# A change to a kernel

A Trainium2 kernel in Tile. Each change is traced through the code before it is run; then its result is given, and at the end why.

## The inputs

From the reference program:

~~~python
D_MODEL = 1024
BATCH = 1
SEQ = 512
DEPTH = 2
MEM_LEN = 256
HEAD_DIM = 64
N_SB_HEADS = 8
N_FOX_HEADS = 8
N_MEM_HEADS = 4
MEM_HEAD_DIM = 128
SB_W = N_SB_HEADS * HEAD_DIM
FOX_W = N_FOX_HEADS * HEAD_DIM
MEM_W = N_MEM_HEADS * MEM_HEAD_DIM
N_BRANCH = 3
IN_W = 3 * SB_W + 3 * FOX_W + N_FOX_HEADS + MEM_W
D_FF = ((8 * D_MODEL // 3 + 127) // 128) * 128
Q_BLOCK = 128
RMS_EPS = 1e-6
kernel_name = 'hybrid_sb_fox_mem_macaron'
_drawn_inputs = setup_inputs
def setup_inputs(seed: int = 0) -> dict:
    key = jax.random.key(seed)
    ks = jax.random.split(key, 32)
    L = DEPTH
    def w(k, shape, fan_in):
        return jax.random.normal(k, shape, jnp.float32) * (fan_in ** -0.5)
    def gain(k, shape):
        return 1.0 + 0.05 * jax.random.normal(k, shape, jnp.float32)
    return {
        'x': jax.random.normal(ks[0], (BATCH, SEQ, D_MODEL), jnp.float32),
        'mem': jax.random.normal(ks[1], (BATCH, MEM_LEN, D_MODEL), jnp.float32),
        'ffn1_pre_g': gain(ks[2], (L, D_MODEL)),
        'ffn1_post_g': gain(ks[3], (L, D_MODEL)),
        'ffn1_w_gate': w(ks[4], (L, D_MODEL, D_FF), D_MODEL),
        'ffn1_w_up': w(ks[5], (L, D_MODEL, D_FF), D_MODEL),
        'ffn1_w_down': w(ks[6], (L, D_FF, D_MODEL), D_FF),
        'mix_pre_g': gain(ks[7], (L, D_MODEL)),
        'mix_post_g': gain(ks[8], (L, D_MODEL)),
        'w_in': w(ks[9], (L, D_MODEL, IN_W), D_MODEL),
        'b_forget': 2.0 + 0.5 * jax.random.normal(ks[10], (L, N_FOX_HEADS), jnp.float32),
        'mem_norm_g': gain(ks[11], (D_MODEL,)),
        'w_mem_kv': w(ks[12], (L, D_MODEL, 2 * MEM_W), D_MODEL),
        'w_gate': w(ks[13], (L, D_MODEL, N_BRANCH * D_MODEL), D_MODEL),
        'b_gate': 0.02 * jax.random.normal(ks[14], (L, N_BRANCH * D_MODEL), jnp.float32),
        'w_br_sb': w(ks[15], (L, SB_W, D_MODEL), SB_W),
        'w_br_fox': w(ks[16], (L, FOX_W, D_MODEL), FOX_W),
        'w_br_mem': w(ks[17], (L, MEM_W, D_MODEL), MEM_W),
        'w_out': w(ks[18], (L, D_MODEL, D_MODEL), D_MODEL),
        'ffn2_pre_g': gain(ks[19], (L, D_MODEL)),
        'ffn2_post_g': gain(ks[20], (L, D_MODEL)),
        'ffn2_w_gate': w(ks[21], (L, D_MODEL, D_FF), D_MODEL),
        'ffn2_w_up': w(ks[22], (L, D_MODEL, D_FF), D_MODEL),
        'ffn2_w_down': w(ks[23], (L, D_FF, D_MODEL), D_FF),
    }
def setup_inputs(seed=0):
    import zlib
    import numpy as np
    out = dict(_drawn_inputs(seed))
    spreads = {}
    factors = {'mem_norm_g': 5.854, 'b_gate': 7.169}
    for name, (base, spread) in spreads.items():
        noise = np.random.default_rng([zlib.crc32(name.encode()), seed]).standard_normal(out[name].shape)
        drawn = base * np.exp(spread * noise) if base else spread * noise
        out[name] = __import__('jax').numpy.asarray(drawn.astype(out[name].dtype))
    for name, factor in factors.items():
        out[name] = (out[name] * factor).astype(out[name].dtype)
    return out
~~~

## The kernel

This version passes the check below. Parts that the changes do not touch are left out, as marked.

~~~python
import itertools
from contextlib import ExitStack, contextmanager
import concourse.bass as bass
import concourse.tile as tile
from concourse import mybir
from concourse.masks import make_identity
from concourse._compat import with_exitstack
F32 = mybir.dt.float32
F32R = mybir.dt.float32r
BF16 = mybir.dt.bfloat16
AF = mybir.ActivationFunctionType
ALU = mybir.AluOpType
AX = mybir.AxisListType
PSUM = bass.MemoryType.PSUM
P = 128
# ... lines 16 to 45 left out
):
    nc = tc.nc
    _, S, D = x.shape
    M = mem.shape[1]
    L = w_in.shape[0]
    NT = S // P
    ND = D // P
    MT = M // P
# ... lines 54 to 58 left out
    NF = 22
    FC = 8
    NC = 2
    TRI = (0, 512, 896, 1152)
    TRIW = 1280
    QLO = (0, 128, 256, 256)
    cst = ctx.enter_context(tc.tile_pool(name="cst", bufs=1))
    sb = ctx.enter_context(tc.tile_pool(name="sb", bufs=1))
# ... lines 67 to 78 left out
    def tmp(name):
        return sb.tile([P, S], F32, tag="f32t", bufs=6, name=name)
    BUFS = {"u": 2, "v": 6, "q": 2, "k": 2, "o": 8, "tri": 2, "raw": 4, "rs": 2, "cs": 1, "wh": 4, "wl": 4, "f": 4}
    def stile(shape, tag, name, dt=F32R):
        return sb.tile(shape, dt, tag=tag, bufs=BUFS[tag], name=name)
    def blk(tag, name):
        return stile([P, 2, S], tag, name)
    def pbank(tag, name):
        return ps.tile([P, S], F32, tag=tag, bufs=4, name=name)
    gain_srcs = (ffn1_pre_g, ffn1_post_g, mix_pre_g, mix_post_g, ffn2_pre_g, ffn2_post_g)
    memg = cst.tile([P, ND], F32, name="memg")
# ... lines 90 to 92 left out
    def vectors():
        vecs, n = tmp("vecs"), L * 3 * ND
        nc.gpsimd.dma_start(vecs[0:ND, 0:P], mem_norm_g.rearrange("(d p) -> d p", p=P))
        nc.gpsimd.dma_start(vecs[0:n, P:2 * P], b_gate.rearrange("l (d p) -> (l d) p", p=P))
        yield 0.0
        pt = pbank("z", "vecs_t")
        nc.tensor.transpose(pt[:, 0:ND], vecs[0:ND, 0:P], ident[0:ND, 0:ND])
        nc.tensor.transpose(pt[:, P:P + n], vecs[0:n, P:2 * P], ident[0:n, 0:n])
        nc.scalar.copy(memg[:], pt[:, 0:ND])
        bias = pt[:, P:P + n].rearrange("p (l d) -> p l d", l=L)
        nc.scalar.mul(hbgate[:], bias, 0.5)
        yield 0.2
# ... lines 105 to 134 left out
        at = next(k for k in reversed(range(len(traced))) if traced[k] is mark or traced[k].name == mark.name) + 1
# ... lines 136 to 143 left out
    HALVES = (slice(0, S // 2), slice(S // 2, S))
    FULL = slice(0, S)
    def split(h_ap, l_ap, src, scale=None, later=False):
        if scale is None:
            both = [nc.scalar.copy(h_ap, src)]
            make = lambda: nc.vector.tensor_tensor(l_ap, src, h_ap.bitcast(F32), ALU.subtract)
        else:
            both = [nc.scalar.activation(h_ap, src, AF.Copy, scale=scale)]
            make = lambda: nc.vector.scalar_tensor_tensor(l_ap, src, scale, h_ap.bitcast(F32), ALU.mult, ALU.subtract)
        if later:
            return make
        both.append(make())
        if Q.pinned:
            for ins in both:
                tc.keep_in_program_order(ins)
    def mm3(pt, lh, ll, rh, rl, start, stop, free=False):
        nc.tensor.matmul(pt, lh, rh, start=start, stop=False, skip_group_check=free)
        nc.tensor.matmul(pt, lh, rl, start=False, stop=False, skip_group_check=free)
        nc.tensor.matmul(pt, ll, rh, start=False, stop=stop, skip_group_check=free)
    def gemm(pt, units, m, act, order=None, part=slice(None)):
        tiles = [(un, k) for un in units for k in range(un.nk)]
        order = order or range(len(tiles))
# ... lines 166 to 175 left out
    PE_US = 1 / 2370.0
    class Unit:
        def __init__(self, src, k0, nk, c0, ncol, name, scale=None):
            self.tags, self.place = ("wh", "wl"), "raw"
            self.src, self.k0, self.nk, self.c0, self.ncol, self.name, self.scale = src, k0, nk, c0, ncol, name, scale
            self.h = self.raw = None
        def waits(self):
# ... lines 183 to 185 left out
        def fetch(self):
            if not self.waits():
# ... lines 188 to 211 left out
    class GateUnit(Unit):
        def __init__(self, br, dp, name, ready):
            super().__init__(gsave[br, :, dp // 2], 0, 2, dp % 2 * S, S, name)
            self.ready = ready
        def waits(self):
            return self.raw is None and self.h is None and self.ready()
        def fetch(self):
            if not self.waits():
                return
            Q.fetched += 1
            self.raw = stile([P, 2, S], "raw", "ga_" + self.name, F32)
            nc.sync.dma_start(self.raw[:], self.src[:, :, self.c0:self.c0 + S].rearrange("i p x -> p i x"))
        def load(self):
            self.fetch()
            self.h = self.raw
# ... lines 227 to 235 stand in the diff
            self.lent = False
            if twin is not None:
                twin.lent = True
# ... lines 239 to 245 stand in the diff
            issue = nc.gpsimd if how else nc.sync
            return issue.dma_start(dst, src[r:r + self.nk * P, c:c + self.ncol].rearrange("(k p) c -> p k c", p=P), **how)
        def fetch(self):
# ... lines 249 to 251 left out
            if self.n in self.SUMS:
                i, one, two = self.SUMS[self.n]
# ... lines 254 to 259 stand in the diff
                self.block(self.raw[:], self.BLOCKS[self.n])
        def load(self):
# ... lines 262 to 264 left out
            if self.twin is not None:
                self.raw = self.twin.raw
            if self.n in self.SUMS:
# ... lines 268 to 274 stand in the diff
            if self.raw is not None and not self.lent:
# ... lines 276 to 278 left out
    class Keep:
        def __init__(self, make):
            self.make, self.got = make, {}
        def get(self, *key):
# ... lines 283 to 300 stand in the diff
        banks = [pbank(tag, f"{name}_{e}") for e in range(len(parts))]
        for pt, part in zip(banks, parts):
            nc.scalar.copy(pt[:], part)
        return banks
# ... lines 305 to 331 left out
    def wpair(src, ktiles, c0, name, scale=None):
        return [Unit(src, k, min(4, ktiles - k), c0, 256, f"{name}_{k}", scale) for k in range(0, ktiles, 4)]
    class Queue:
        AHEAD = 4
        def __init__(self):
            self.jobs, self.at, self.gen, self.hold = [], 0, None, False
            self.chains, self.t = [], 0.0
            self.fetched = 0
            self.pinned = False
            self.since = 0.0
        def add(self, units, run, ready=None):
            self.jobs.append((units, run, ready))
            return len(self.jobs)
# ... lines 345 to 379 left out
        def fetch_ahead(self):
            for units, _, _ in self.jobs[self.at:]:
                for un in units:
                    if un.waits():
# ... lines 384 to 386 left out
        def until(self, n):
            while self.at < n and self.step(n) is not None:
                pass
# ... lines 390 to 393 left out
        def spawn(self, chain, after=0.0):
            self.chains.append([self.t + after, chain])
        def weave(self, chain, limit, must=0):
# ... lines 397 to 416 left out
    Q = Queue()
    hT = []
    hsave = nc.dram_tensor("hsave", (NT, P, D), F32, kind="Internal").ap()
    gsave = nc.dram_tensor("gsave", (3, 2, 2, P, D), F32, kind="Internal").ap()
    mn_saved = nc.dram_tensor("mn_saved", (2, P, ND, M), F32, kind="Internal").ap()
    HF = (slice(0, S), slice(S, D))
    FULL_D = slice(0, D)
    def new_h(name):
        hT[:] = [stile([P, D], "o", f"h{name}_{t}", F32) for t in range(NT)]
    assert D == 32 * 32
    RS = -16.0
    def rstd(st, a, b=None, pre=None):
# ... lines 429 to 438 left out
        nc.scalar.activation(y, y, AF.Exp, scale=-0.5)
        nc.vector.scalar_tensor_tensor(w, m, y, y, ALU.mult, ALU.mult)
# ... lines 441 to 455 stand in the diff
                i, l = self.g_pre
                for row, c in zip(rows, HF):
                    nc.scalar.dma_start(row, gain_srcs[i][l:l + 1, c])
                self.gq = stile([P, D], self.tag, "gq" + self.name, F32)
# ... lines 460 to 475 stand in the diff
                self.us = [stile([P, 4, 2, S], "u", f"us_{self.name}_{i}") for i in range(2)]
        def result(self, t, hf, src):
            sq = tmp(f"sq{self.name}_{t}_{hf}")
            self.squared(src, self.sf[t], hf, sq[:])
            self.scaled(self.fs[t][:, HF[hf]], src, hf)
        def last_part(self, t, hf, c, pt, i):
# ... lines 482 to 488 stand in the diff
                return
# ... lines 490 to 503 left out
        def normed(self, t, parts=(FULL_D,)):
# ... lines 505 to 507 left out
        def turned(self, t):
            self.alloc()
            ts_ = slice(t * P, (t + 1) * P)
            for hf in range(2):
# ... lines 512 to 515 left out
                split(self.us[hf][:, :, 0, ts_], self.us[hf][:, :, 1, ts_],
                      pt[:].rearrange("p (e q) -> p e q", e=4), scale=RS)
            self.done.add(t)
# ... lines 519 to 539 stand in the diff
            s = tmp(f"s{name}_{f}")
# ... lines 541 to 550 stand in the diff
                hr[i] = stile([P, 2, S], HR[i], f"hr{name}_{i}", F32)
# ... lines 552 to 613 left out
        def feature_major(f, of=(0, 1)):
            for i in of:
                u = st.pop(("hid", f, i))
                for b in range(2):
# ... lines 618 to 627 left out
                        continue
# ... lines 629 to 647 stand in the diff
            if src.name != "x":
# ... lines 649 to 685 left out
        def plain(f, ug, uu):
# ... lines 687 to 696 left out
            pu = [pbank("mm", f"pu{name}_{f + m}") for m in range(2)]
# ... lines 698 to 700 left out
        def both(uns, pts):
            for un in uns:
                for k in range(un.nk):
                    kk = un.k0 + k
                    for m, pt in enumerate(pts):
# ... lines 706 to 727 stand in the diff
                elif n == 3:
# ... lines 729 to 731 left out
                elif n == 5:
# ... lines 733 to 780 stand in the diff
            for job in later:
                Q.add(*job)
            later.clear()
        def some(n):
            for one in itertools.islice(todo, n):
                Q.add(*one)
# ... lines 787 to 796 left out
        todo = turns(TG[0])
        if halves:
            start, after = next(todo), None
# ... lines 800 to 802 left out
            Q.add([], lambda: halved(EARLY, ug, uu, 1), src.ready(range(NT)))
# ... lines 804 to 812 stand in the diff
            un.tags = place
# ... lines 814 to 854 stand in the diff
        AFTER = {(0, 0): ((0, 1),), (0, 1): ((1, 1),), (1, 1): ((2, 1), (3, 1)), (2, 1): ((2, 0),), (2, 0): ((3, 0),)}
        banks = {}
        def seed(hf, ts):
            for t, b in AFTER.get((ts[0], hf), ()) if carry else ():
                parts = HALVES if halves(b, t) else (FULL,)
# ... lines 860 to 864 left out
        def tiles(uns, hf, ts, done=None):
            seeded = (ts[0], hf) in banks
            pts = [banks.pop((t, hf))[0] if seeded else pbank("mm", f"p{name}_{hf}_{t}") for t in ts]
# ... lines 868 to 900 left out
        uns = [[Unit(w, k, 2, hf * S, S, f"{name}_{i}_{k}") for k in range(0, ktiles, 2)] for i, hf in enumerate((0, 1, 0))]
# ... lines 902 to 920 left out
    def mem_squares():
        for t in range(MT):
            raw, ss = stile([P, D], "rs", f"mst{t}", F32), mem_rstd[:, t]
            nc.sync.dma_start(raw[:], mem[0, t * P:(t + 1) * P, :])
            nc.scalar.activation(raw[:], raw[:], AF.Square, accum_out=ss[:, 0:1])
    def mem_rates():
        a, b = (mem_rstd[:, :, i] for i in range(2))
        nc.vector.tensor_scalar(a, a, 1.0 / D, EPS, ALU.mult, ALU.add)
        nc.scalar.activation(b, a, AF.Ln)
        nc.scalar.activation(b, b, AF.Exp, scale=-0.5)
        nc.vector.tensor_tensor(a, a, b, ALU.mult)
# ... lines 932 to 970 stand in the diff
            kt = stile([P, 2, 2, M], "v", f"mk{l}_{c}")
            pt = pbank("mm", f"pmk{l}_{c}")
            for m in range(2):
                for un1 in un:
                    for k in range(un1.nk):
                        kk, cols = un1.k0 + k, slice(m * P, (m + 1) * P)
# ... lines 977 to 983 left out
        def values(un):
            if un[0].k0 == 0:
                pvs.extend(pbank("mm", f"pmv{l}_{t}") for t in range(MT))
            for un1 in un:
                for t, pt in enumerate(pvs):
                    yield from vproj(un1, mact, t, pt)
            if un[0].k0 > 0:
                for t, pt in enumerate(pvs):
                    vs.append(stile([P, 2, S], "v", f"mv{l}_{t}"))
                    split(vs[t][:, 0], vs[t][:, 1], pt[:])
        for c in range(2):
            un = wpair(w_mem_kv[l], ND, c * 256, f"mk{l}_{c}")
# ... lines 996 to 1002 stand in the diff
            kk = un.k0 + k
# ... lines 1004 to 1007 left out
        t = stile([P, 1 + 2 * TRIW // P, P], "tri", name)
        nc.gpsimd.memset(t[:, 0].bitcast(F32), 0.0)
        return t
    def tri_part(t, part, kt, lo=0):
# ... lines 1012 to 1016 left out
        r, rl, _ = HEAD_ROWS[j]
# ... lines 1018 to 1028 left out
        tri = tri_tile("pt" + name)
# ... lines 1030 to 1035 left out
    def stick_head(q, k, value, j, ot, name, ahead):
# ... lines 1037 to 1039 left out
        rest = [stile([P, 2, S], "rs", f"a{name}_{x}", F32) for x in range(2)]
        for x, (rows, pz) in enumerate(zip(banks, pzs)):
# ... lines 1042 to 1060 left out
        yield ("wait", W_SB0)
        wt = transposed(ptile, name)
        yield ("pe", 1.1)
        yield ("wait", W_SB1)
# ... lines 1065 to 1067 left out
        r, ro, _ = HEAD_ROWS[j]
        rs_ = slice(ro.start, min(ro.stop, 104))
        qk = stile([P, 2, S], "rs", "qk" + name)
# ... lines 1071 to 1075 left out
    def fox_head(q, k, value, j, qk, ot, name, ahead):
        rc = slice(0, 104 if j == 0 else P)
        ptile, stats = {}, sb.tile([P, NT, 2], F32, tag="st", bufs=2, name="st" + name)
# ... lines 1079 to 1098 left out
        yield ("wait", W_FX0)
        tri = transposed(ptile, name)
        yield ("pe", 1.1)
        yield ("wait", W_FX1)
        attend(pbank("mm", "pv" + name), j, value, tri, ot, name)
        yield ("pe", 1.2)
    def mem_head(q, ks, vs, hd, outs, name):
        scale = P ** -0.5
        pts = []
# ... lines 1108 to 1129 left out
        yield ("wait", W_MM0)
        tri = stile([P, 2, MT * S], "tri", "pt" + name)
# ... lines 1132 to 1139 left out
        yield ("wait", W_MM1)
# ... lines 1141 to 1154 left out
    SETS = (0, 1, 2)
    FOX = (2, 3, 0, 1)
    def forget_cumsum(l, fl, holder):
        pt = pbank("mm", f"pfl{l}")
# ... lines 1159 to 1163 left out
        nc.scalar.activation(a, a, AF.Exp, scale=-1.0)
# ... lines 1165 to 1167 left out
        cs = stile([P, S], "cs", f"cs{l}")
        nc.gpsimd.memset(cs[:].bitcast(F32), 0.0)
        nc.scalar.copy(cs[0:NH], b)
        nc.vector.tensor_tensor(cs[32:32 + NH], b, cs[0:NH].bitcast(F32), ALU.subtract)
# ... lines 1172 to 1178 stand in the diff
            for m in range(2):
                i = 2 * c + m
# ... lines 1181 to 1261 left out
                t = stile([P, 2, 4, S // 2], "tri", f"ag{l}_{n}")
# ... lines 1263 to 1269 left out
        def settle(br, i, j, banks=None):
# ... lines 1271 to 1323 left out
        def merge(br, w_br, dp, early=0, tag="mm"):
# ... lines 1325 to 1334 left out
            def run():
# ... lines 1336 to 1338 left out
                for m in range(2):
# ... lines 1340 to 1349 left out
                    if br == 1:
                        mt = blk("v" if d < 4 else "qk"[d % 2], f"ms{l}_{d}")
                        split(mt[:, 0], mt[:, 1], md)
                        st["ms"].append(mt)
            if early:
# ... lines 1355 to 1370 stand in the diff
            yield from q_mem(c, un)
# ... lines 1372 to 1396 left out
        for i, (br, _) in enumerate(heads):
# ... lines 1398 to 1415 left out
        def reload():
            dst.begin()
            new_h(f"m{l}")
            for i in range(NT):
                nc.sync.dma_start(hT[i][:], hsave[i])
        down(w_out[l], ND, lambda k, c=FULL: list_act(st["ms"])(k, c), lambda t, hf, pt, last: pt, f"wo{l}", dst, marks, reload)
        def run():
            Q.until(marks["tri"])
            st["o", 2] = []
            def mems():
# ... lines 1426 to 1428 left out
                def part(g):
                    for kind, us_ in g:
                        yield (kind, us_)
                        if kind == "wait":
# ... lines 1433 to 1435 left out
                for i in range(NMH):
# ... lines 1437 to 1439 left out
                    for kind, us_ in gen:
                        if kind == "wait" and i + 1 == NMH:
# ... lines 1442 to 1460 left out
            def causal(n):
# ... lines 1462 to 1467 left out
                for kind, us_ in begun.pop(n, None) or head_of(n):
# ... lines 1469 to 1478 left out
                    if kind == "wait" and steps == 2 and n == 0:
# ... lines 1480 to 1488 left out
    LAYERS = range(L)
# ... lines 1490 to 1498 stand in the diff
    def begin():
        sub = subs[0]
        new_h("x")
        Q.hold = True
        nc.sync.dma_start(hT[0][:], x[0, 0:P, :])
        warm(6)
        sub.gains(quick=True)
        nc.sync.dma_start(hT[1][:], x[0, P:2 * P, :])
        ug = Q.jobs[0][0][:4]
        for un in ug[2:]:
            un.place = "v"
        for un in ug[:2]:
            un.fetch()
        nc.sync.dma_start(hT[2][:], x[0, 2 * P:3 * P, :])
        for un in ug[2:]:
# ... lines 1514 to 1518 left out
        def turn(t, hf):
            ts_ = slice(t * P, (t + 1) * P)
            pt = pbank("z", f"utx_{t}_{hf}")
            for e in range(4):
                d = 4 * hf + e
                nc.tensor.transpose(pt[:, e * P:(e + 1) * P], sub.fs[t][:, d * P:(d + 1) * P], ident[:])
            lows[t, hf] = split(sub.us[hf][:, :, 0, ts_], sub.us[hf][:, :, 1, ts_],
                                pt[:].rearrange("p (e q) -> p e q", e=4), scale=RS, later=True)
# ... lines 1527 to 1563 left out
        for t, us_ in ((2, 8.0), (3, 3.2)):
            yield ("wait", us_)
# ... lines 1566 to 1571 left out
    nc.vector.memset(wsb[:, 0:S], 0.0)
# ... lines 1573 to 1594 stand in the diff
        'mix_pre_g', 'mix_post_g', 'w_in', 'b_forget', 'mem_norm_g', 'w_mem_kv', 'w_gate', 'b_gate',
        'w_br_sb', 'w_br_fox', 'w_br_mem', 'w_out',
        'ffn2_pre_g', 'ffn2_post_g', 'ffn2_w_gate', 'ffn2_w_up', 'ffn2_w_down']
def kernel(**inputs):
# ... lines 1599 to 1603 left out
    for name in _INS:
        a = _np.ascontiguousarray(inputs[name])
        arrays[f"in_{name}_dram"] = a
        args.append(nc.dram_tensor(f"in_{name}_dram", a.shape, mybir.dt.from_np(a.dtype), kind="ExternalInput").ap())
    args.append(nc.dram_tensor("out_0_dram", (1, 512, 1024), F32, kind="ExternalOutput").ap())
# ... lines 1609 to 1612 left out
~~~

## The check

Each version is built for the chip and then run in the instruction-level simulator with its race detector on. The run must end, and the outputs must be finite and agree with the reference within bounds. A version can fail by a data race, a semaphore race, a deadlock, NaN or inf, wrong values, a read of memory that it has not written, or a refusal by the build. The simulator fills memory that was never written with NaN and refuses most reads of bytes that still belong to an earlier tile. Tile gives a tile its slot at its first write; tiles of one tag take their slots in the order in which the code first writes them, while other ready work may be reordered; a deadlock over slots is found when the kernel is built.

## Change 1, to the kernel above

~~~diff
--- before.py
+++ after.py
@@ -227,9 +227,10 @@
         def gate(self, m):
             return self.h[:, :, HALVES[m]]
     class BlockUnit(Unit):
-        BLOCKS = {0: (0, 0), 3: (1, 1), 1: (1, 0), 6: (1, 0)}
+        BLOCKS = {0: (0, 0), 3: (1, 1), 4: (1, 1), 1: (1, 0), 6: (1, 0)}
         SUMS = {2: (0, (0, 1), (0, 0)), 5: (1, (1, 1), (0, 1))}
-        def __init__(self, n, src, rows, k0, nk, ncol, keep, name, pair=None, behind=None, twin=None):
+        def __init__(self, n, src, rows, k0, nk, ncol, keep, name, pair=None, behind=None, twin=None, adds=False):
+            self.adds = adds
             super().__init__(src, k0, nk, 0, ncol, name)
             self.n, self.rows, self.keep, self.fetched = n, rows, keep, False
             self.pair, self.behind, self.twin = pair, behind, twin
@@ -239,7 +240,7 @@
         def waits(self):
             return not self.fetched and (self.behind is None or self.behind.h is not None)
         def ring(self):
-            return self.n in self.BLOCKS and self.twin is None
+            return self.n in self.BLOCKS and self.twin is None and not self.adds
         def block(self, dst, b, **how):
             r = (b[0] * self.rows + self.k0) * P
             src, c = (self.src, b[1] * self.ncol) if self.pair is None else (self.pair[b[1]], self.c0)
@@ -254,6 +255,8 @@
                 t = self.keep.get(i, self.k0)
                 tc.keep_in_program_order(self.block(t, one))
                 tc.keep_in_program_order(self.block(t, two, accum_op=ALU.add))
+            if self.adds:
+                self.block(self.keep.get(0, self.k0), self.BLOCKS[self.n], accum_op=ALU.add)
             if self.ring():
                 Q.fetched += 1
                 self.raw = stile([P, self.nk, self.ncol], "raw", "raw_" + self.name, F32)
@@ -268,7 +271,8 @@
                 src = self.keep.get(self.SUMS[self.n][0], self.k0)
             elif self.n in (3, 6):
                 src = self.keep.get(0, self.k0)
-                nc.vector.tensor_tensor(src, src, self.raw[:], ALU.add)
+                if not self.adds:
+                    nc.vector.tensor_tensor(src, src, self.raw[:], ALU.add)
             else:
                 src = self.raw[:]
             self.split_from(src)
@@ -283,18 +287,22 @@
             if key not in self.got:
                 self.got[key] = self.make(*key)
             return self.got[key]
-    def block_units(order, keep, rows, nm, src, before, pair=None, c0=0):
+    def block_units(order, keep, rows, nm, src, before, pair=None, c0=0, at=0, share=True):
         made = {}
         for n in order:
             for k in range(0, rows, 2):
-                behind, twin = None, None
+                behind, twin, adds = None, None, not share and n in (3, 6)
+                if adds:
+                    behind = made[2 if n == 3 else 3, k]
                 if n in (2, 5):
-                    behind = made[n // 2 * 2 - 2 + n // 5, k] if before is None else before[4 if n == 2 else 5, k]
-                if n == 4 or n == 6 and order.index(1) == 5:
+                    behind = made[n // 2 * 2 - 2 + n // 5, k] if before is None else before(n, k)
+                if share and (n == 4 or n == 6 and order.index(1) == 5):
                     twin = made[n - 1 if n == 4 else 1, k]
-                made[n, k] = BlockUnit(n, src, rows, k, 2, S, keep, f"{nm}_{n}_{k}", pair, behind, twin)
-                made[n, k].c0 = c0
-        return made, [(n, [made[n, k] for k in range(0, rows, 2)]) for n in order]
+                made[n, k] = un = BlockUnit(n, src, rows, k, min(2, rows), S, keep, f"{nm}_{n}_{k}", pair, behind, twin, adds)
+                un.c0, un.at = c0, at + k
+        return made, {n: [made[n, k] for k in range(0, rows, 2)] for n in order}
+    def following(made):
+        return None if made is None else lambda n, k: made[4 if n == 2 else 5, k]
     SUM = (0, 1, 2, 0, 2, 0, 0)
     TO = ((0, 0), (0, 0), (1, 1), (0, 1), (0, 1), (1, 1), (1, 0))
     def seeds(tag, name, parts):
@@ -441,15 +449,15 @@
         nc.vector.scalar_tensor_tensor(y, w, -3.0, y, ALU.add, ALU.mult)
         return y
     class Sub:
-        def __init__(self, name, g_post, g_pre, half, tag, slack=0.0):
-            self.slack = slack
+        def __init__(self, name, g_post, g_pre, half, tag, waits=None, sign=(1.0, 1.0)):
+            self.waits, self.sign, self.after = waits or [(W_H, u + n) for u, n in zip(W_U, W_N)], sign, 0
             self.name, self.g_post, self.g_pre, self.half, self.tag = name, g_post, g_pre, half, tag
             self.done, self.us = set(), []
         def ready(self, tiles):
             return lambda: self.done.issuperset(tiles)
         def begin(self):
             self.fs = [stile([P, D], "f", f"f{self.name}_{t}", F32) for t in range(NT)]
-        def gains(self, quick=False):
+        def gains(self, quick=False, parts=("gp", "gq")):
             if quick:
                 ones, rows = tmp("ones")[0:1, 0:P], [tmp(f"grow{hf}")[0:1] for hf in range(2)]
                 nc.vector.memset(ones, 1.0)
@@ -460,16 +468,18 @@
                 self.spread = [pbank("mm", f"gq{self.name}_{hf}") for hf in range(2)]
                 for pt, row in zip(self.spread, rows):
                     tc.keep_in_program_order(nc.tensor.matmul(pt[:], ones, row, start=True, stop=True))
-            if self.g_post is not None:
+            if "gp" in parts and self.g_post is not None:
                 self.gp = gain_row(*self.g_post, self.tag, "gp" + self.name)
-            if self.g_pre is not None and not quick:
+            if "gq" in parts and self.g_pre is not None and not quick:
                 self.gq = gain_row(*self.g_pre, self.tag, "gq" + self.name)
+            if "gp" not in parts:
+                return
             self.sf, self.sh = ([sb.tile([P, 6], F32, tag="ns" + x, bufs=NT, name=f"n{x}{self.name}_{t}")
                                  for t in range(NT)] for x in "fh")
         def squared(self, src, st, a, junk):
             nc.scalar.activation(junk, src, AF.Square, accum_out=st[:, a:a + 1])
         def scaled(self, dst, src, hf):
-            c = RS * (0.5 if self.half else 1.0)
+            c = RS * (0.5 if self.half else 1.0) * self.sign[hf]
             nc.vector.scalar_tensor_tensor(dst, src, c, self.gp[:, HF[hf]], ALU.mult, ALU.mult)
         def alloc(self):
             if not self.us:
@@ -482,7 +492,7 @@
             f, h, st = self.fs[t], hT[t], self.sf[t]
             s, fc = tmp(f"fe{i}"), f[:, HF[hf]][:, c]
             self.squared(pt, st, 2 * i, s[:, S // 2:])
-            nc.vector.scalar_tensor_tensor(fc, pt, RS * (0.5 if self.half else 1.0), self.gp[:, HF[hf]][:, c],
+            nc.vector.scalar_tensor_tensor(fc, pt, RS * (0.5 if self.half else 1.0) * self.sign[hf], self.gp[:, HF[hf]][:, c],
                                            ALU.mult, ALU.mult)
             if i == 0:
                 nc.vector.tensor_scalar(st[:, 1:2], st[:, 0:1], st[:, 1:2], D * EPS, ALU.add, ALU.add)
@@ -519,21 +529,24 @@
         def chain(self, t):
             self.residual(t)
             if self.g_pre is not None:
-                yield ("wait", W_H)
+                yield ("wait", self.waits[t][0])
                 self.normed(t)
-                yield ("wait", W_U[t] + self.slack + (W_N[t] if self.slack == 0.0 else 0.0))
+                yield ("wait", self.waits[t][1])
+                Q.until(self.after)
                 self.turned(t)
                 yield ("pe", 0.9)
     W_H, W_U = 4.8, (8.0, 7.0, 7.0, 5.7)
     W_N = (0.0, 0.0, 3.0, 2.0)
+    W_A = ((4.8, 14.0), (4.8, 14.5), (5.5, 11.0), (7.5, 11.0))
+    W_C = ((4.8, 14.0), (4.8, 14.5), (4.8, 8.5), (6.0, 9.0))
     TG = (0, 4, 8, 12, 16)
     EARLY = NF - 2
     HR = 8 * ("o",)
     ORDER = (0, 2, 3, 4, 5, 1, 6)
     FIRST = (0, 1, 2, 3, 4, 5, 6)
-    def ffn(l, src, wg, wu, wd, dst, name, spare, aside=None):
-        hid, st = {}, {}
-        hr = {}
+    LAST = (0, 2, 1, 3, 4, 5, 6)
+    def ffn(l, src, wg, wu, wd, dst, name, spare, aside=(), final=None):
+        st, hr = {}, {}
         halves = src.name == "x"
         act = lambda k, c=FULL: quad_act(src.us)(k, c)
         def silu(f, pg):
@@ -541,10 +554,9 @@
             nc.scalar.activation(s[:], pg[:], AF.Silu)
             return s
         def hidden(f, s, pu):
-            nc.vector.tensor_tensor(s[:], pu[:], s[:], ALU.mult)
-            t = blk("q", f"hid{name}_{f}")
-            hid[f] = t[:, 0], t[:, 1]
-            split(*hid[f], s[:])
+            if f == EARLY:
+                st["last", 2] = stile([P, 2, S], "q", f"hr{name}_{f}", F32)
+            nc.vector.tensor_tensor(st["last", 2][:, f - EARLY], pu[:], s[:], ALU.mult)
         def pair(f):
             i = f // 2
             if i not in hr:
@@ -629,19 +641,13 @@
                     if i == 0:
                         st["last", b] = stile([P, 2, S], "v", f"hr{name}_{f2}", F32)
                     nc.scalar.copy(st["last", b][:, :, HALVES[i]], out_)
-        def last_hidden():
-            for b in range(2):
-                both = [stile([P, 2, S], "v", f"hid{name}_{TG[-1] + 2 * b}{x}") for x in "hl"]
-                split(*(t[:] for t in both), st["last", b][:])
-                for m in range(2):
-                    hid[TG[-1] + 2 * b + m] = tuple(t[:, m] for t in both)
         def group(f):
             order = FIRST if f == TG[0] else ORDER
             top = max((1, 4), key=order.index)
             keep = Keep(lambda i, k0: stile([P, 2, S], "v", f"kt{name}_{f}_{i}_{k0}", F32)[:])
-            st["units"], jobs = block_units(order, keep, ND // 2, f"t{name}_{f}", wg[l], st.get("units"),
+            st["units"], jobs = block_units(order, keep, ND // 2, f"t{name}_{f}", wg[l], following(st.get("units")),
                                             (wg[l], wu[l]), f * P)
-            for n, uns in jobs:
+            for n, uns in jobs.items():
                 yield uns, (lambda n=n, uns=uns: gate_up(f, n, uns, top))
             yield [], lambda: feature_major(f)
         def park():
@@ -706,22 +712,26 @@
                         cols = slice(m * P, (m + 1) * P)
                         mm3(pt[:], un.h[:, k, cols], un.l[:, k, cols], *act(kk), kk == 0, kk == ND - 1, free=True)
                         yield 3 * S * PE_US
-        def down_out(t, hf, pt, seeded):
-            if seeded:
-                return pt
-            f = dst.fs[t][:, HF[hf]]
-            nc.vector.tensor_tensor(f, f, pt, ALU.add)
-            return f
+        def pieces(ci):
+            if ci < 2:
+                return [(slice(2 * b, 2 * b + 2), lambda i, j, b=b: hr[FC // 2 * ci + 2 * j + b][:, :, HALVES[i]]) for b in range(2)]
+            return [(slice(0, 2), lambda i, j: st["last", j][:, :, HALVES[i]]),
+                    (slice(2, 3), lambda i, j: st["last", 2][:, j:j + 1, HALVES[i]])]
+        def factor_parts(ci, n):
+            nm, k = f"a{name}_{ci}_{n}", (4, 4, 3)[ci]
+            if ci == 2:
+                return tuple(stile([P, k, S // 2], "rs", nm + x)[:] for x in "hl")
+            if n == 6:
+                t = stile([P, 2, k, S // 2], ("k", "tri")[ci], nm)
+                return t[:, 0], t[:, 1]
+            if ci == 0:
+                st["a", n] = stile([P, 2, 2, k, S // 2], "u", nm)
+            return st["a", n][:, ci, 0], st["a", n][:, ci, 1]
         def first_factor(ci, n):
-            nm = f"{name}_{ci}_{n}"
-            if ci == 0:
-                st["a", n] = stile([P, NC, 2, FC // 2, S // 2], "u", f"a{nm}")
-            h, l = (st["a", n][:, ci, x] for x in range(2))
+            h, l = st["a", n, ci] = factor_parts(ci, n)
             if n == 2:
-                st["s", ci] = stile([P, FC // 2, S // 2], "v", f"as{nm}", F32)[:]
-            for b in range(2):
-                a = lambda i, j: hr[FC // 2 * ci + 2 * j + b][:, :, HALVES[i]]
-                two = slice(2 * b, 2 * b + 2)
+                st["s", ci] = stile([P, (4, 4, 3)[ci], S // 2], ("v", "v", "q")[ci], f"as{name}_{ci}", F32)[:]
+            for two, a in pieces(ci):
                 s = st["s", ci][:, two] if ("s", ci) in st else None
                 if n == 2:
                     nc.vector.tensor_tensor(s, a(1, 1), a(1, 0), ALU.subtract)
@@ -733,48 +743,88 @@
                     nc.vector.tensor_tensor(s, a(0, 0), a(1, 0), ALU.subtract)
                 from_ = a(*((0, 0), (0, 1), None, None, None, None, (1, 1))[n]) if n in (0, 1, 6) else s
                 split(h[:, two], l[:, two], from_, scale=-1.0 if n == 3 else None)
+        def reload(tiles):
+            if tiles[0] == 0:
+                hT.clear()
+            for t in tiles:
+                hT.append(stile([P, D], "o", f"h{name}_{t}", F32))
+                nc.sync.dma_start(hT[t][:], hsave[t] if src.name != "x" else x[0, t * P:(t + 1) * P, :])
         def product(ci, n, uns):
             if n == 0 and ci == 0:
                 dst.begin()
             at = DOWN.index((n, ci)) + 1
             if at < len(DOWN):
                 first_factor(*reversed(DOWN[at]))
+            if (n, ci) == (4, 2):
+                dst.gains(parts=("gp",))
+                reload((0, 1))
+            elif (n, ci) == (5, 0):
+                dst.gains(parts=("gq",))
+                reload((2, 3))
+            elif (n, ci) == (2, 1):
+                st["b", 1] = seeds("mm", f"pd{name}_1", [dst.fs[e][:, HF[0]] for e in range(2)])
             if n in (0, 2) and ci == 0:
                 st["b", SUM[n]] = [pbank("z", f"pd{name}_{n}_{e}") for e in range(2)]
             pts = st["b", SUM[n]]
-            h, l = (st["a", n][:, ci, x] for x in range(2))
-            opens, ends = n in (0, 2) and ci == 0, n in (1, 4, 6) and ci == NC - 1
-            for un in uns:
-                for k in range(un.nk):
-                    kk = un.k0 + k
-                    for e in range(2):
-                        c = slice(e * P, (e + 1) * P)
-                        mm3(pts[e][:], h[:, kk, c], l[:, kk, c], un.h[:, k], un.l[:, k], opens and kk == 0,
-                            ends and kk == FC // 2 - 1, free=True)
-                        yield 3 * S * PE_US
-            if ci < NC - 1:
+            h, l = st["a", n, ci]
+            opens, ends = n in (0, 2) and ci == 0, n in (1, 4, 6) and ci == 2
+            i, hf = TO[n]
+            tiles = [(un, k) for un in uns for k in range(un.nk)]
+            at_end = n == 6 and ci == 2
+            def step(un, k, e, c=FULL):
+                cols, last = slice(e * P, (e + 1) * P), ends and (un, k) == tiles[-1]
+                kk = un.at + k
+                mm3(pts[e][:, c], h[:, kk, cols], l[:, kk, cols], un.h[:, k, c], un.l[:, k, c], opens and (un, k) == tiles[0],
+                    last, free=True)
+                return 3 * (c.stop - c.start) * PE_US
+            if not at_end:
+                for (un, k), e in itertools.product(tiles, range(2)):
+                    yield step(un, k, e)
+            else:
+                Q.hold = True
+                for e in range(2):
+                    t = 2 * i + e
+                    parts = HALVES if e and dst.g_pre is None else (FULL,)
+                    for x, c in enumerate(parts):
+                        for un, k in tiles:
+                            yield step(un, k, e, c)
+                        if len(parts) > 1:
+                            dst.last_part(t, hf, c, pts[e][:, c], x)
+                    if len(parts) == 1:
+                        dst.result(t, hf, pts[e][:])
+                        Q.spawn(dst.chain(t))
+                Q.hold = False
                 return
-            i, hf = TO[n]
+            if ci < 2:
+                return
             for e in range(2):
                 f = dst.fs[2 * i + e][:, HF[hf]]
                 if n in (4, 5):
                     nc.vector.tensor_tensor(f, f, pts[e][:], ALU.add)
                 else:
                     nc.scalar.copy(f, pts[e][:])
-            if n == 4:
-                st["b", 1] = seeds("z", f"pd{name}_1", [dst.fs[e][:, HF[0]] for e in range(2)])
-        DOWN = [(n, ci) for n in ORDER for ci in range(NC)]
+            for e in range(2):
+                t = 2 * i + e
+                for hf in {4: (1, 0), 5: (1,)}.get(n, ()):
+                    dst.result(t, hf, dst.fs[t][:, HF[hf]])
+                if n == 4:
+                    Q.spawn(dst.chain(t))
+        DOWN = [(n, ci) for n in LAST for ci in range(3)]
         def products():
-            def keeper(ci):
-                def make(i, k0):
-                    if k0 == 0:
-                        st["bt", ci, i] = stile([P, 2, 2, S], ("k", "tri")[ci], f"bt{name}_{ci}_{i}", F32)
-                    return st["bt", ci, i][:, k0 // 2]
-                return Keep(make)
-            rounds = [dict(block_units(ORDER, keeper(ci), FC // 2, f"d{name}_{ci}", wd[l, ci * FC * P:(ci + 1) * FC * P],
-                                       st["units"])[1]) for ci in range(NC)]
+            def sums(ci, i):
+                if ("bt", ci, i) not in st:
+                    st["bt", ci, i] = stile([P, (4, 5, 2)[ci], S], ("k", "tri", "v")[ci], f"bt{name}_{ci}_{i}", F32)
+                return st["bt", ci, i]
+            last = st["units"]
+            behind = following(last), following(last), lambda n, k: last[6, 2]
+            rounds = []
+            for ci, lo, rows in ((0, 0, 4), (1, FC, 4), (2, 2 * FC, 2), (2, 2 * FC + 4, 1)):
+                where = (lambda i, k0: sums(1, i)[:, 4:5]) if rows == 1 else lambda i, k0, ci=ci: sums(ci, i)[:, k0:k0 + 2]
+                rounds.append(block_units(LAST, Keep(where), rows, f"d{name}_{ci}_{rows}", wd[l, lo * P:(lo + 2 * rows) * P],
+                                          behind[ci], at=2 * (rows == 1), share=False)[1])
             for n, ci in DOWN:
-                yield rounds[ci][n], (lambda n=n, ci=ci: product(ci, n, rounds[ci][n]))
+                uns = rounds[ci][n] + (rounds[3][n] if ci == 2 else [])
+                yield uns, (lambda n=n, ci=ci, uns=uns: product(ci, n, uns))
         marks, todo = {}, iter(())
         later = []
         def behind():
@@ -804,9 +854,9 @@
         else:
             after = turns(TG[1])
             start, then, ahead = next(todo), next(todo), next(after)
-            marks["early"] = start[0] + then[0]
-            Q.add(marks["early"] + ahead[0], start[1], src.ready((0, 1)))
-            Q.add([], then[1])
+            marks["early"] = start[0] + then[0] if spare else []
+            Q.add(marks["early"] + ahead[0] if spare else start[0], start[1], src.ready((0, 1)))
+            Q.add([] if spare else then[0], then[1])
             Q.add(ahead[0], after_loading(ug, ahead[1]))
             Q.add(ug + uu, lambda: plain(EARLY, ug, uu), src.ready(range(NT)))
         for un, place in zip(marks["early"], ("tri", "tri", (spare, spare), (spare, spare))):
@@ -814,41 +864,42 @@
         Q.add([], lambda: iter(park() or ()))
         marks["first"] = len(Q.jobs)
         add_sums()
+        aside = iter(aside)
+        def besides(n):
+            for job in itertools.islice(aside, n):
+                Q.add([], job)
         if halves:
             some(1)
             add_sums()
         some(8)
-        if name == "a0":
-            Q.add([], vectors)
-            Q.add([], lambda: iter(mem_squares() or ()))
+        besides(1)
         for g in TG[1:]:
             todo = after if g == TG[1] and after is not None else turns(g)
             some(1 if todo is after else 2)
             over, later[:] = later[1:], later[:1]
             behind()
-            some(7)
+            if g == TG[2]:
+                some(2)
+                for _ in range(5):
+                    besides(1)
+                    some(1)
+            else:
+                some(7)
             later[:] = over
         later.clear()
         Q.add([], lambda: feature_major(TG[-1], (0,)))
         todo = downs()
         some(1)
         Q.add([], lambda: feature_major(TG[-1], (1,)))
-        some(12)
-        norm = aside() if aside is not None else None
-        if aside is not None:
-            Q.add([], lambda: iter((next(norm),)))
-            Q.add([], lambda: iter((next(norm),)))
-        Q.add([], lambda: iter(last_hidden() or ()))
+        some(DOWN.index((4, 2)) - 1)
+        marks["late"] = len(Q.jobs)
+        some(1 + 3)
+        dst.after = len(Q.jobs)
+        some(2)
+        if final is not None:
+            Q.add([], lambda: iter(final() or ()))
         some(1)
-        if aside is not None:
-            Q.add([], lambda: norm)
-        f0 = NC * FC
-        hact = lambda k, c=FULL: tuple(part[:, c] for part in hid[f0 + k])
-        def reload():
-            new_h(name)
-            for t in range(NT):
-                nc.sync.dma_start(hT[t][:], hsave[t] if src.name != "x" else x[0, t * P:(t + 1) * P, :])
-        down(wd[l, f0 * P:], NF - f0, hact, down_out, f"d{name}", dst, marks, reload, carry=True)
+        marks["end"] = len(Q.jobs)
         return marks
     def down(w, ktiles, act, emit, name, dst, marks, before=None, carry=False):
         PAIRS = ((0, 1), (2, 3))
@@ -932,39 +983,44 @@
         nc.vector.tensor_tensor(a, a, b, ALU.mult)
         nc.vector.tensor_scalar(a, a, -0.5, 1.5, ALU.mult, ALU.add)
         nc.vector.tensor_tensor(b, b, a, ALU.mult)
-    def mem_norm(l, mn):
-        mn[:] = [stile([P, ND, M], "tri", f"mn{l}_{i}") for i in range(2)]
-        if l > 0:
-            yield 0.0
-            for t, saved in zip(mn, mn_saved):
-                nc.sync.dma_start(t[:].bitcast(F32), saved)
-            yield 0.0
-            return
+    def mem_turned():
         raws = []
+        mem_rates()
         for t in range(MT):
-            raws.append(stile([P, D], "rs", f"mraw{l}_{t}", F32))
+            raws.append(stile([P, D], "o", f"mraw{t}", F32))
             nc.sync.dma_start(raws[t][:], mem[0, t * P:(t + 1) * P, :])
-        mem_rates()
-        yield 0.0
-        for t in range(MT):
             nc.vector.tensor_scalar(raws[t][:], raws[t][:], mem_rstd[:, t, 1:2], None, ALU.mult)
-        yield 0.0
-        for i in range(ND // 2):
-            pt = pbank("z", f"mt{l}_{i}")
+        def turn(i):
+            pt = pbank("z", f"mt_{i}")
             for j in range(2):
                 for t in range(MT):
                     nc.tensor.transpose(pt[:, j * M + t * P:j * M + (t + 1) * P],
                                         raws[t][:, (2 * i + j) * P:(2 * i + j + 1) * P], ident[:])
+            yield 0.45
+            h, l = tmp(f"mh_{i}")[:], tmp(f"ml_{i}")[:]
             for j in range(2):
-                d = 2 * i + j
-                src = pt[:, j * M:(j + 1) * M]
-                nc.scalar.activation(mn[0][:, d], src, AF.Copy, scale=memg[:, d:d + 1])
-                nc.vector.scalar_tensor_tensor(mn[1][:, d], src, memg[:, d:d + 1],
-                                               mn[0][:, d].bitcast(F32), ALU.mult, ALU.subtract)
-            yield 0.45
-        if L > 1:
-            for t, saved in zip(mn, mn_saved):
-                nc.sync.dma_start(saved, t[:].bitcast(F32))
+                c, gain = slice(j * M, (j + 1) * M), memg[:, 2 * i + j:2 * i + j + 1]
+                nc.scalar.activation(h[:, c].bitcast(F32R), pt[:, c], AF.Copy, scale=gain)
+                nc.vector.scalar_tensor_tensor(l[:, c].bitcast(F32R), pt[:, c], gain, h[:, c], ALU.mult, ALU.subtract)
+            for x, part in enumerate((h, l)):
+                nc.sync.dma_start(mn_saved[x][:, 2 * i:2 * i + 2], part.rearrange("p (j m) -> p j m", j=2))
+        return turn
+    def mem_ahead():
+        turn = []
+        def norms():
+            turn.append(mem_turned())
+            yield 0.0
+        def squares():
+            yield from vectors()
+            mem_squares()
+        yield squares
+        yield norms
+        for i in range(ND // 2):
+            yield lambda i=i: turn[0](i)
+    def mem_load(l, mn):
+        mn[:] = [stile([P, ND, M], "tri", f"mn{l}_{i}") for i in range(2)]
+        for t, saved in zip(mn, mn_saved):
+            nc.sync.dma_start(t[:].bitcast(F32), saved)
     def mem_kv(l, mn, ks, vs):
         mact = lambda k: (mn[0][:, k], mn[1][:, k])
         def keys(c, un):
@@ -996,7 +1052,7 @@
             Q.add(un, lambda c=c, un=un: keys(c, un))
         un = [Unit(w_mem_kv[l], k, 2, S, S, f"mv{l}_{k}") for k in range(0, ND, 2)]
         Q.add(un[:2], lambda: values(un[:2]))
-        return Q.add(un[2:], lambda: values(un[2:]))
+        Q.add(un[2:], lambda: values(un[2:]))
     def vproj(un, act, t, pt):
         ts_ = slice(t * P, (t + 1) * P)
         for k in range(un.nk):
@@ -1172,7 +1228,7 @@
         for c in (0, 32):
             nc.gpsimd.tensor_copy(cs[64 + c:64 + c + NH], cs[c:c + NH])
         holder["cs"] = cs
-    def mixing(l, src, ks, vs, values, dst):
+    def mixing(l, src, mn, ks, vs, dst):
         act = lambda k, c=FULL: quad_act(src.us)(k, c)
         st, marks, settled = {}, {}, []
         def q_mem(c, un):
@@ -1355,16 +1411,16 @@
                 marks["begun", br] = min(marks.get(("begun", br), 1 << 20), Q.add(ub, begin))
                 return lambda: Q.add([gates], run)
             return Q.add(ub + [gates], run)
-        marks["values"] = values
         todo, made = [], None
         for br, order in zip(SETS, (FIRST, ORDER, ORDER)):
             keep = Keep(lambda i, k0, br=br: stile([P, 2, S], "v" if br == SETS[1] and i == 0 else "o", f"kt{l}_{br}_{i}_{k0}", F32)[:])
-            made, rounds = block_units(order, keep, ND // 2, f"wg{l}_{br}", w_gate[l][:, br * D:(br + 1) * D], made)
+            made, rounds = block_units(order, keep, ND // 2, f"wg{l}_{br}", w_gate[l][:, br * D:(br + 1) * D], following(made))
             top = max((1, 4), key=order.index)
-            todo.append([(uns, lambda br=br, n=n, uns=uns, top=top: block_gates(br, n, uns, top)) for n, uns in rounds])
+            todo.append([(uns, lambda br=br, n=n, uns=uns, top=top: block_gates(br, n, uns, top)) for n, uns in rounds.items()])
         Q.add(*todo[0].pop(0), src.ready((0, 1)))
         Q.add(*todo[0].pop(0))
         Q.add(*todo[1].pop(0))
+        mem_kv(l, mn, ks, vs)
         summed = input_sums(st, src, f"m{l}", factor)
         def queries(c, un):
             next(summed)
@@ -1490,9 +1546,9 @@
     kvs = [([], []) for _ in LAYERS]
     subs = [Sub("x", None, (0, 0), False, "k")]
     for l in LAYERS:
-        subs.append(Sub(f"a{l}", (1, l), (2, l), True, "k", 6.0 if l == 0 else 7.5))
+        subs.append(Sub(f"a{l}", (1, l), (2, l), True, "v", W_A, (1.0, -1.0)))
         subs.append(Sub(f"b{l}", (3, l), (4, l), False, "v"))
-        subs.append(Sub(f"c{l}", (5, l), (0, l + 1) if l < L - 1 else None, True, "k"))
+        subs.append(Sub(f"c{l}", (5, l), (0, l + 1) if l < L - 1 else None, True, "v", W_C, (1.0, -1.0)))
     def warm(n):
         for _ in range(n):
             tc.keep_in_program_order(nc.tensor.matmul(wps[:], wsb[:, 0:P], wsb[:, 0:S], start=True, stop=True))
@@ -1573,22 +1629,19 @@
     mc = None
     for l in LAYERS:
         i, mn = 3 * l, []
-        ma = ffn(l, subs[i], ffn1_w_gate, ffn1_w_up, ffn1_w_down, subs[i + 1], f"a{l}", "v",
-                 lambda l=l, mn=mn: mem_norm(l, mn))
-        values = mem_kv(l, mn, *kvs[l])
-        mb = mixing(l, subs[i + 1], *kvs[l], values, subs[i + 2])
+        ma = ffn(l, subs[i], ffn1_w_gate, ffn1_w_up, ffn1_w_down, subs[i + 1], f"a{l}", None if l else "v",
+                 () if l else mem_ahead(), lambda l=l, mn=mn: mem_load(l, mn))
+        mb = mixing(l, subs[i + 1], mn, *kvs[l], subs[i + 2])
         if l == 0:
             Q.weave(begin(), ma["first"])
             more_constants()
         else:
-            for part, units in zip(mc["next"], (ma["early"][:2], ma["early"][2:])):
-                part.extend(units)
             boundary(mc, mc["end"], ma["first"])
         boundary(ma, ma["end"], mb["first"])
         mb["run"]()
         mc = ffn(l, subs[i + 2], ffn2_w_gate, ffn2_w_up, ffn2_w_down, subs[i + 3], f"c{l}", "o")
         for part, units in zip(mb["next"], (mc["early"][:2], mc["early"][2:])):
-                part.extend(units)
+            part.extend(units)
         boundary(mb, mb["end"], mc["first"])
     boundary(mc, mc["end"], mc["end"])
 _INS = ['x', 'mem', 'ffn1_pre_g', 'ffn1_post_g', 'ffn1_w_gate', 'ffn1_w_up', 'ffn1_w_down',
~~~

### Trace

1. Hunks in the diff's order.
 - `BlockUnit`: `BLOCKS` gains `4: (1, 1)`, and a new flag `adds` replaces ring fetch plus vector add by `accum_op=ALU.add` into the keep tile.
 - `block_units`: `at`, `share`, `min(2, rows)`, a callable `before`, a dict as second result.
 - `Sub`: `waits`, `sign`, `after`, split `gains`.
 - `chain`: `Q.until(self.after)`.
 - `hidden`: writes F32 into `st["last", 2]` (tag q); `last_hidden` goes.
 - `pieces`, `factor_parts`, `first_factor`: three chunks, tags u, rs, k, tri, v, q.
 - `reload`: two o tiles at a time.
 - `product`, `products`: order `LAST`, PSUM tags z and mm, direct `result` and `chain`.
 - Job order in `ffn`; `down` no longer called there.
 - Memory norm: raws in o, `mn_saved` written through `tmp` tiles, `mem_load` into tri.
 - `mixing`: `mem_kv` after three gate jobs. Subs a and c move to tag v.

2. Is the product algebra right, with `sign=(1.0, -1.0)`? By `SUM` and `TO`, C01 = M0+M3+M2+M4, C11 = M2+M0+M3+M5, C10 = M0+M3+M5+M6, C00 = M0+M1. The second factors are B00, B10, B01+B00, that plus B11, B11, B11+B01, and the fourth plus B10. The first factors printed are A00, A01, A11-A10, a negated sum for n=3, A00-A10 for n=5, A11 for n=6. The coefficient of B01 in C01 comes out as (A11-A10) - (A11-A10+A00) = -A00. So column half 1 is produced negated. `c = RS * (...) * self.sign[hf]` turns it back, in `scaled` and in `last_part`. The squares do not see the sign. The n=3 and n=4 sums are in left-out lines 729 to 731; they are unchanged and shared by all chunks.

3. Does every feature meet its weight row? Chunks 0 and 1 cover rows 0..7 and 8..15 in halves of 4: `hr[4*ci + 2*j + b]` gives features 8ci+4j+2b. Chunk 2 has (16, rows 2) and (20, rows 1). Half j of the first is 16+2j, which is `st["last", j]`; half j of the second is 20+j, which is `st["last", 2][:, j:j+1]`. `un.at + k` runs 0,1,2,3 for four rows, 0,1 for two, and 2 for one. The factor has k=3 planes, so index 2 is inside. 8+8+6 = 22 = `NF`.

4. Does the in-place B sum keep its order? For n=3, `behind = made[2, k]`, so the DMA is emitted only after the n=2 split; for n=6 it is behind n=3. The split reads the keep tile, the accumulate writes it, the next split reads it. These touch one tracked tile, so Tile waits on completion; the warning of the Trainium skill (DMA: Bandwidth & Descriptors) that an accumulate beside another access loses data needs two accesses in flight, and the dependencies exclude that. The accumulate is issued from GpSimd, as that page demands. `adds` units skip the vector add, and `self.raw` stays None for them. Closed.

5. For n=4 without a twin, `ring()` is true, `BLOCKS[4]` exists, and `src = self.raw[:]`. With rows 1, raw is `[P, 1, S]` and the source slice is 128 rows. Closed.

6. PSUM. n=0 takes two z banks until n=6; n=2 takes two z banks until n=4. That is all four z, so n=1 sits in mm, seeded at (2,1) from `dst.fs[e][:, HF[0]]`, which n=0 wrote at its end. n=1 never opens a group, so it adds only where written bits are set (the Trainium skill, PSUM page: ScalarE writes do not set bits). An mm bank last filled by full 512-column matmuls has them set: `plain` and `both` write full or covering widths there. Printed transposes use z. The users in left-out lines cannot be checked, so a small doubt stays. The chains' transposes come after n=4, when the n=2 banks are free.

7. Tag o, 8 slots. Eight `hr` tiles live into `LAST`. At (4,2), `first_factor(5, 0)` comes before `reload((0, 1))`. n=5 reads j=0 only, so hr[0], hr[1] are finished: two slots. At (5,0), `first_factor(5, 1)` finishes hr[4], hr[5]: two more. n=6 reads j=1 from hr[2], hr[3], hr[6], hr[7], untouched. Before that, `mraw` takes two o slots in group TG[2], where hr[0..3] are live; the four turns finish inside the group before hr[6], hr[7] are needed. Closed.

8. Tag v, 6 slots: `last` 0 and 1, `bt` 2/0 and 2/1, `s` 0 and 1 make 6; `s` 2 is in q beside `st["last", 2]`, 2 of 2. gp comes at (4,2) after the last read of `s` 0 in `first_factor(5, 0)`; gq at (5,0) after `s` 1. The next `ffn` group needs four kt tiles beside gp and gq, 6 again, and `spare` is None for layer 1, so nothing more is placed there.

9. Tags k, tri, rs, u. The n=6 chunk 0 factor takes a k slot at (5,2), after `bt` 0/1 was loaded in (5,0). The n=6 chunk 1 factor takes tri at (6,0), after round 3 of n=5 read `sums(1, 1)[:, 4:5]` in (5,2). Bytes per partition: `[P,5,S]` 10240 against the tri tile 21*128*4 = 10752; the k tiles are 8192, as before; rs 3072 against 4096. u: `a5` is read up to (5,1), and `dst.us` comes after `Q.until(self.after)`. `after` is set once four jobs from (4,2) are queued, hence past (5,2). No growth.

10. Does `mem_load` before (6,2) close a cycle on tri? The slots hold the n=6 chunk 1 factor, freed by (6,1), and `bt` 1/0, whose plane 4 is read by the n=6 load of the one-row round. mn 1 waits for that split. The split waits for its accumulate DMA and for wh/wl slots freed by matmuls, none of which needs mn. No cycle in the printed lines; mn_saved was written in layer 0's group TG[2].

11. Results. C00 is final at n=1, C01 at n=4: `{4: (1, 0)}` scales both for t=0,1 and spawns the chains. n=5 scales half 1 of t=2,3, and the end of n=6 scales half 0, or `last_part` does for t=3. gp, hT 0 and 1 exist since the start of (4,2); gq and hT 2, 3 since (5,0), before `normed` and the later chains. Closed.

12. Memory path. The generator yields squares, norms and four turns; `besides` takes 1 and then 5. `vectors` writes memg before the turns read it. DMA shapes are [P,2,M] on both sides. The removed `marks["values"]` and the marks formerly set by `down` may be read in `boundary` or other left-out lines; these lines are not visible. `Q.until` inside a chain depends on left-out `step`, which is likewise unseen.

13. Weighing: slots, rows, signs and order close everywhere the lines are printed. The riskiest new access is the in-place accumulate on the shared keep plane, closed by `behind = made[2 if n == 3 else 3, k]` and tile tracking; the tightest slot point is gp at (4,2), closed by the factor call before it. Remaining doubt lies in the mm seed's bits, re-entry of `step`, and slot cycles across the boundary into `mixing`. The forecast is a pass.

Verdict before the run: it passes the check (chance of passing: 68 in 100).

### Result

The version passed the check.

## Why change 1 passed

A near version deadlocked:

~~~text
DeadlockException: Deadlock detected!
Tile cs1_17071 (needed by I-17072, InstMemset from kernel.py::1219) is waiting for a slot of tag 'cs' of pool 'sb' (bufs=1); all of that tag's slots are held by cs0_6458.
Tile raw_da0_2_2_3_0_2515 (needed by I-2516, InstDMACopy from kernel.py::247) is waiting for a slot of tag 'raw' of pool 'sb' (bufs=4); all of that tag's slots are held by raw_da0_0_4_3_0_2365, raw_da0_0_4_3_2_2371, raw_da0_1_4_3_0_2402, raw_da0_1_4_3_2_2408.
Tile aa0_2_4h_2869 (needed by I-2872, InstTensorCopy from kernel.py::148) is waiting for a slot of tag 'rs' of pool 'sb' (bufs=2); all of that tag's slots are held by aa0_2_3h_2756, aa0_2_3l_2757.
[cut]
~~~

From that version to this one:

~~~diff
--- before.py
+++ after.py
@@ -228,7 +228,8 @@
             return self.h[:, :, HALVES[m]]
     class BlockUnit(Unit):
-        BLOCKS = {0: (0, 0), 3: (1, 1), 1: (1, 0), 6: (1, 0)}
+        BLOCKS = {0: (0, 0), 3: (1, 1), 4: (1, 1), 1: (1, 0), 6: (1, 0)}
         SUMS = {2: (0, (0, 1), (0, 0)), 5: (1, (1, 1), (0, 1))}
-        def __init__(self, n, src, rows, k0, nk, ncol, keep, name, pair=None, behind=None, twin=None):
+        def __init__(self, n, src, rows, k0, nk, ncol, keep, name, pair=None, behind=None, twin=None, adds=False):
+            self.adds = adds
             super().__init__(src, k0, nk, 0, ncol, name)
             self.n, self.rows, self.keep, self.fetched = n, rows, keep, False
@@ -240,5 +241,5 @@
             return not self.fetched and (self.behind is None or self.behind.h is not None)
         def ring(self):
-            return self.n in self.BLOCKS and self.twin is None
+            return self.n in self.BLOCKS and self.twin is None and not self.adds
         def block(self, dst, b, **how):
             r = (b[0] * self.rows + self.k0) * P
@@ -255,4 +256,6 @@
                 tc.keep_in_program_order(self.block(t, one))
                 tc.keep_in_program_order(self.block(t, two, accum_op=ALU.add))
+            if self.adds:
+                self.block(self.keep.get(0, self.k0), self.BLOCKS[self.n], accum_op=ALU.add)
             if self.ring():
                 Q.fetched += 1
@@ -269,5 +272,6 @@
             elif self.n in (3, 6):
                 src = self.keep.get(0, self.k0)
-                nc.vector.tensor_tensor(src, src, self.raw[:], ALU.add)
+                if not self.adds:
+                    nc.vector.tensor_tensor(src, src, self.raw[:], ALU.add)
             else:
                 src = self.raw[:]
@@ -284,14 +288,16 @@
                 self.got[key] = self.make(*key)
             return self.got[key]
-    def block_units(order, keep, rows, nm, src, before, pair=None, c0=0, at=0):
+    def block_units(order, keep, rows, nm, src, before, pair=None, c0=0, at=0, share=True):
         made = {}
         for n in order:
             for k in range(0, rows, 2):
-                behind, twin = None, None
+                behind, twin, adds = None, None, not share and n in (3, 6)
+                if adds:
+                    behind = made[2 if n == 3 else 3, k]
                 if n in (2, 5):
                     behind = made[n // 2 * 2 - 2 + n // 5, k] if before is None else before(n, k)
-                if n == 4 or n == 6 and order.index(1) == 5:
+                if share and (n == 4 or n == 6 and order.index(1) == 5):
                     twin = made[n - 1 if n == 4 else 1, k]
-                made[n, k] = un = BlockUnit(n, src, rows, k, min(2, rows), S, keep, f"{nm}_{n}_{k}", pair, behind, twin)
+                made[n, k] = un = BlockUnit(n, src, rows, k, min(2, rows), S, keep, f"{nm}_{n}_{k}", pair, behind, twin, adds)
                 un.c0, un.at = c0, at + k
         return made, {n: [made[n, k] for k in range(0, rows, 2)] for n in order}
@@ -816,5 +822,5 @@
                 where = (lambda i, k0: sums(1, i)[:, 4:5]) if rows == 1 else lambda i, k0, ci=ci: sums(ci, i)[:, k0:k0 + 2]
                 rounds.append(block_units(LAST, Keep(where), rows, f"d{name}_{ci}_{rows}", wd[l, lo * P:(lo + 2 * rows) * P],
-                                          behind[ci], at=2 * (rows == 1))[1])
+                                          behind[ci], at=2 * (rows == 1), share=False)[1])
             for n, ci in DOWN:
                 uns = rounds[ci][n] + (rounds[3][n] if ci == 2 else [])
~~~

The easiest place to break is the `raw` ring of 4. `DOWN` runs n outside and ci inside, so all three chunks of n=3 come before any n=4.

In the near version the `share` test is absent and n=4 is the twin of n=3, so each n=3 raw tile is lent until n=4 loads. Chunks 0 and 1 lend two each. These are the holders in the message: `raw_da0_0_4_3_0_2365`, `raw_da0_0_4_3_2_2371`, `raw_da0_1_4_3_0_2402` and `raw_da0_1_4_3_2_2408`. Chunk 2 needs a fifth, `raw_da0_2_2_3_0_2515`, before (4,0) can free one, which is a cycle. The `rs` wait of `aa0_2_4h_2869` likely follows, since (3,2) cannot finish with `aa0_2_3h_2756` and `aa0_2_3l_2757`. The `cs` wait is likely downstream.

Here `share=False` removes the twin. With `adds` true, n=3 takes no raw slot: `ring()` is false and the DMA accumulates into the keep tile. n=4 fetches (1, 1) itself and lends it to nobody. `behind = made[2 if n == 3 else 3, k]` holds each accumulate until the former sum is split. For n=6 the twin was already absent, as `LAST.index(1)` is 2, not 5.

The rule, that a slot frees only after its tile's last access, comes from Tile; the message names the holders.

On a chip. No chip run of this version is shown, and a pass in the simulator leaves that open.

The trace in hindsight. The forecast was right. Steps 4 and 5 came nearest: step 4 closes the accumulate's order, and step 5 notes that n=4 has no twin, yet neither counts the ring.

Step 13 claims more than the trace had shown in "slots, rows, signs and order close everywhere the lines are printed": the slots do close in this version, but no step counts `raw`. With lending, n=3 would need 2+2+2 tiles before the first n=4 against 4 slots; chunk 2 takes one for its two-row round and one for its one-row round. Without lending, n=3 needs 0.

Steps 2, 6 and 12 rested partly on left-out lines. The pass settles, for the simulator, the mm seed's written bits, re-entry through `Q.until`, the removed marks and the slots into `mixing`.

To carry over. When a loop over rounds gains a chunk, count the ring tiles lent from one round to a later one over all chunks in between, and compare that with the tag's `bufs`. When a DMA accumulate replaces the lending, check that it is issued only behind the split of the former sum.
